# A change to a kernel

A Trainium2 kernel in Tile. Each change is traced through the code before it is run; then its result is given, and at the end why.

## The inputs

From the reference program:

~~~python
D_MODEL = 1024
BATCH = 1
SEQ = 256
DEPTH = 2
DEC_BATCH = 1
DEC_SEQ = 2048
PAST_LEN = 512
GRID_W = 64
N_MIXERS = 2
N_CONV_LAYERS = (DEPTH + 1) // 2
N_NA_LAYERS = DEPTH // 2
CONV_WIDTH = D_MODEL
CONV_K = 31
N_HEADS = 16
HEAD_DIM = D_MODEL // N_HEADS
NA_WIDTH = N_HEADS * HEAD_DIM
NA_ROW_WIN = 8
NA_COL_WIN = 16
Q_BLOCK = 128
EPS = 1e-6
NEG_INF = -1e30
kernel_name = 'hybrid_conv_natten_prefix_dit_step'
_drawn_inputs = setup_inputs
def setup_inputs(seed: int = 0) -> dict:
    key = jax.random.key(seed)
    ks = jax.random.split(key, 20)
    f32 = jnp.float32
    nrm = lambda k, shape, s: jax.random.normal(k, shape, f32) * s
    return {
        'x_prompt': nrm(ks[0], (BATCH, SEQ, D_MODEL), 1.0),
        'x_sample': nrm(ks[1], (DEC_BATCH, DEC_SEQ, D_MODEL), 1.0),
        'c': nrm(ks[2], (DEC_BATCH, D_MODEL), 1.0),
        'cache_k': nrm(ks[3], (DEC_BATCH, N_NA_LAYERS, PAST_LEN, N_HEADS, HEAD_DIM), 1.0),
        'cache_v': nrm(ks[4], (DEC_BATCH, N_NA_LAYERS, PAST_LEN, N_HEADS, HEAD_DIM), 1.0),
        'c_ctx': nrm(ks[5], (D_MODEL,), 1.0),
        'norm_g': 1.0 + nrm(ks[6], (DEPTH, D_MODEL), 0.02),
        'ada_w': nrm(ks[7], (DEPTH, D_MODEL, 3 * D_MODEL), 0.5 * D_MODEL ** -0.5),
        'ada_b': nrm(ks[8], (DEPTH, 3 * D_MODEL), 0.02),
        'conv_w_in': nrm(ks[9], (N_CONV_LAYERS, D_MODEL, 3 * CONV_WIDTH), D_MODEL ** -0.5),
        'conv_dw_w': nrm(ks[10], (N_CONV_LAYERS, CONV_K, CONV_WIDTH), CONV_K ** -0.5),
        'conv_dw_b': nrm(ks[11], (N_CONV_LAYERS, CONV_WIDTH), 0.02),
        'conv_ln_g': 1.0 + nrm(ks[12], (N_CONV_LAYERS, CONV_WIDTH), 0.02),
        'conv_ln_b': nrm(ks[13], (N_CONV_LAYERS, CONV_WIDTH), 0.02),
        'conv_w_out': nrm(ks[14], (N_CONV_LAYERS, CONV_WIDTH, D_MODEL), CONV_WIDTH ** -0.5),
        'na_w_in': nrm(ks[15], (N_NA_LAYERS, D_MODEL, 4 * NA_WIDTH), D_MODEL ** -0.5),
        'na_rpb': nrm(ks[16], (N_NA_LAYERS, N_HEADS, 2 * NA_ROW_WIN - 1, 2 * NA_COL_WIN - 1), 0.1),
        'na_w_out': nrm(ks[17], (N_NA_LAYERS, NA_WIDTH, D_MODEL), NA_WIDTH ** -0.5),
        'final_g': 1.0 + nrm(ks[18], (D_MODEL,), 0.02),
    }
def setup_inputs(seed=0):
    import zlib
    import numpy as np
    out = dict(_drawn_inputs(seed))
    spreads = {}
    factors = {'cache_k': 5.229,
     'cache_v': 4.376,
     'norm_g': 2.965,
     'conv_dw_b': 8.0,
     'conv_ln_g': 8.0,
     'conv_ln_b': 8.0,
     'na_rpb': 64.0,
     'final_g': 8.202}
    for name, (base, spread) in spreads.items():
        noise = np.random.default_rng([zlib.crc32(name.encode()), seed]).standard_normal(out[name].shape)
        drawn = base * np.exp(spread * noise) if base else spread * noise
        out[name] = __import__('jax').numpy.asarray(drawn.astype(out[name].dtype))
    for name, factor in factors.items():
        out[name] = (out[name] * factor).astype(out[name].dtype)
    return out
~~~

## The kernel

This version passes the check below. Parts that the changes do not touch are left out, as marked.

~~~python
from contextlib import ExitStack
import numpy as np
import concourse.bass as bass
import concourse.tile as tile
from concourse import mybir
from concourse._compat import with_exitstack
from concourse.masks import make_identity
F32 = mybir.dt.float32
F32R = mybir.dt.float32r
BF16 = mybir.dt.bfloat16
AF = mybir.ActivationFunctionType
ALU = mybir.AluOpType
AX = mybir.AxisListType
P = 128
D = 1024
NK = D // P
NPR = 256
NSA = 2048
NTOK = NPR + NSA
TAPS = 31
HALF = TAPS // 2
GAP = NPR + HALF
VCOLS = GAP + NSA
EPS = 1e-6
NH = 16
DH = 64
GW = 64
KR = 8
KC = 16
# ... lines 30 to 32 left out
BIAS_ROWS = 15
BIAS_COLS = 48
RPB_PAD = 160
KEY_ROWS = [(0, 11), (4, 15), (12, 15), (20, 12)]
JFIRST = [0, 1, 3, 4]
JKIND = [0, 1, 1, 2]
JBIAS = [16, 8, 8, 0]
GKIND = [0, 1, 1, 2]
class Kern:
    def __init__(self, ctx, tc, io):
        self.tc, self.nc, self.io = tc, tc.nc, io
        self.ctx = ctx
        self.cp = ctx.enter_context(tc.tile_pool(name="consts", bufs=1))
        self.dr = ctx.enter_context(tc.tile_pool(name="scratch", bufs=1, space=bass.MemoryType.DRAM))
        d = lambda name, shape: self.dr.tile(shape, F32, name=name, tag=name)
        self.zc_d = d("zc_d", [D, NTOK])
        self.vc_d = d("vc_d", [D, VCOLS])
        self.x1_d = d("x1_d", [NTOK, D])
# ... lines 51 to 57 stand in the diff
        self.gate_d = d("gate_d", [2, 2, D])
        self.rpb_d = d("rpb_d", [NH, P, BIAS_ROWS, BIAS_COLS])
    def round_pool(self, out, src):
        self.nc.gpsimd.tensor_scalar(out=out, in0=src, scalar1=1.0, scalar2=1.0, op0=ALU.mult, op1=ALU.mult)
    def rest_pool(self, lo, src, hi):
        self.nc.gpsimd.tensor_tensor(out=lo, in0=src, in1=hi.bitcast(F32), op=ALU.subtract)
    def rest_dve(self, lo, src, hi):
        self.nc.vector.tensor_tensor(out=lo, in0=src, in1=hi.bitcast(F32), op=ALU.subtract)
    def t4(self, dt, name, shape=None):
        return self.sp.tile(shape or [P, NK, P], dt, tag="t4", name=name)
    def st(self, dt, name, shape):
        return self.sp.tile(shape, dt, tag="st", name=name)
    def slot(self, dt, name, shape):
        return self.sp.tile(shape, dt, tag="slot", name=name)
    def mm_bank(self, name, tag="mm"):
        return self.ps.tile([P, 512], F32, tag=tag, name=name)
    def tok_rows(self, src, t0, n):
        return (self.io["x_prompt"] if src == "p" else self.io["x_sample"])[0, t0 : t0 + n, :]
    def col(self, src, t0):
        return t0 if src == "p" else NPR + t0
    def constants(self):
        nc, cp, io = self.nc, self.cp, self.io
# ... lines 80 to 82 left out
        nc.vector.memset(self.ones, 1.0 / D)
# ... lines 84 to 86 left out
        rows = self.st(F32, "vrows", [NK * len(names), P])
        for i, (nm, r) in enumerate(names):
            v = io[nm] if nm == "c_ctx" else io[nm][r]
            nc.sync.dma_start(rows[NK * i : NK * i + NK, :], v.rearrange("(k p) -> k p", p=P))
        nc.scalar.activation(rows[0 : 2 * NK, :], rows[0 : 2 * NK, :], AF.Silu)
        pt = self.mm_bank("vec_ps")
        nr = NK * len(names)
        nc.tensor.transpose(pt[:, :nr], rows, self.ident[:nr, :nr])
        self.vecs = cp.tile([P, len(names), NK], F32, tag="vecs", name="vecs")
        nc.vector.tensor_copy(self.vecs.rearrange("p a k -> p (a k)"), pt[:, :nr])
        self.cs = cp.tile([P, NK, 2], F32, tag="cs", name="cs")
        nc.vector.tensor_copy(self.cs, self.vecs[:, 0:2, :].rearrange("p g k -> p k g"))
        self.norm_g = [self.vecs[:, 2, :], self.vecs[:, 3, :]]
        self.dw_b, self.ln_g, self.ln_b = (self.vecs[:, i, :] for i in (4, 5, 6))
        wrow = self.slot(F32, "dw_rows", [TAPS, D])
        nc.sync.dma_start(wrow, io["conv_dw_w"][0])
        self.dw = cp.tile([P, NK, TAPS], F32, tag="dw", name="dw")
        pt = self.mm_bank("dw_ps")
        for k in range(NK):
            nc.tensor.transpose(pt[:, TAPS * k : TAPS * k + TAPS], wrow[:, k * P : k * P + P], self.ident[:TAPS, :TAPS])
        nc.vector.tensor_copy(self.dw.rearrange("p k t -> p (k t)"), pt[:, : NK * TAPS])
# ... lines 108 to 110 left out
    def ada_bias(self, i):
        b = self.slot(F32, f"adab{i}", [2, 3 * D])
        self.nc.sync.dma_start(b, self.io["ada_b"][i].unsqueeze(0).broadcast_to([2, 3 * D]))
        return b
    def ada_chunk(self, i, c, b):
        nc = self.nc
        w = self.slot(F32, f"adaw{i}_{c}", [P, NK, 512])
        nc.sync.dma_start(w, self.io["ada_w"][i][:, c * 512 : c * 512 + 512].rearrange("(k p) n -> p k n", p=P))
        pm = self.mm_bank(f"ada_ps{i}_{c}")
        for k in range(NK):
            nc.tensor.matmul(pm[:2, :], self.cs[:, k, :], w[:, k, :], start=k == 0, stop=k == NK - 1)
        m = self.st(F32, f"adam{i}_{c}", [2, 512])
        nc.vector.tensor_tensor(out=m, in0=pm[:2, :], in1=b[:, c * 512 : c * 512 + 512], op=ALU.add)
        return m
    def ada_cols(self, i, b):
        nc = self.nc
        for c in range(4):
            m = self.ada_chunk(i, c, b)
            pt = self.mm_bank(f"adat_ps{i}_{c}", "tr")
# ... lines 130 to 144 left out
    def spread_row(self, tile, row):
        self.nc.sync.dma_start(tile, row.unsqueeze(0).broadcast_to([P, D]))
        return tile
# ... lines 148 to 159 left out
    def modulated(self, xts, layer, g, hi, lo, c0, name, rest):
        nc = self.nc
        n = P * len(xts)
        for k in range(NK):
            pt = self.mm_bank(f"{name}_t{k}", "tr")
# ... lines 165 to 170 left out
    def hblock(self, layer, src, t0, n):
        name = f"h{layer}_{src}{t0}"
        if n == 512:
            hi, lo = (self.slot(F32R, f"{name}_{s}", [P, NK, n]) for s in ("hi", "lo"))
        else:
# ... lines 176 to 179 left out
            hi, lo = both[:, 0], both[:, 1]
# ... lines 181 to 193 left out
    def weight(self, w, c0, name):
        nc = self.nc
        raw = self.t4(F32, name + "_w")
        nc.sync.dma_start(raw, w[:, c0 : c0 + P].rearrange("(k p) n -> p k n", p=P))
        hi, lo = self.t4(F32R, name + "_wh"), self.t4(F32R, name + "_wl")
# ... lines 199 to 202 left out
    def project(self, out, w, h):
        wh, wl = w
        hh, hl = h
# ... lines 206 to 209 left out
    def conv_in(self, chunk, blocks, during=()):
        nc, io = self.nc, self.io
# ... lines 212 to 226 left out
        for ct in range(NK):
# ... lines 228 to 241 left out
            for part in (1, 0, 2):
                prefetch()
                w = ready.pop(0)
                for src, t0, n, hi, lo in blocks:
                    pm = self.mm_bank(f"ci_ps{chunk}_{ct}_{part}_{src}{t0}")
                    self.project(pm[:, :n], w, (hi, lo))
                    dst = u[:, pos[src, t0] : pos[src, t0] + n]
# ... lines 249 to 273 left out
    def conv_ops(self, chunk, ct, u, c0, c1, v0):
        nc = self.nc
        n = c1 - c0
        nm = f"cv{chunk}_{ct}_{c0}"
        state = {}
        def side():
            acc = self.up.tile([P, n], F32, tag="side", name=nm + "_p", bufs=4)
# ... lines 281 to 297 left out
            v = self.up.tile([P, n], F32, tag="side", name=nm + "_v", bufs=4)
# ... lines 299 to 302 left out
    def conv_norm(self, src, t0, early=False):
        nc = self.nc
        nm = f"ln_{src}{t0}"
        if early:
            work = lambda t: self.t4(F32, nm + t)
            bank = lambda t: self.mm_bank(nm + t, "tr")
        else:
            work = lambda t: self.xp.tile([P, NK, P], F32, tag="ln", name=nm + t, bufs=4)
            bank = lambda t: self.pc.tile([P, 512], F32, tag="ln", name=nm + t, bufs=2)
# ... lines 312 to 322 left out
        pm = bank("_mu")[:, :P]
# ... lines 324 to 327 left out
        pv = bank("_var")[:, :2]
# ... lines 329 to 342 left out
        self.round_pool(yh, v)
        self.rest_pool(yl, v, yh)
        return yh, yl
    def out_weight(self, w, name):
        nc = self.nc
        hi = [self.slot(F32R, f"{name}_h{i}", [P, NK // 2, D]) for i in range(2)]
        lo = [self.slot(F32R, f"{name}_l{i}", [P, NK // 2, D]) for i in range(2)]
        for k in range(NK):
            raw = self.t4(F32, f"{name}_raw{k}", [P, D])
            nc.sync.dma_start(raw, w[k * P : k * P + P, :])
            i, q = divmod(k, NK // 2)
            nc.scalar.copy(hi[i][:, q, :], raw)
            self.rest_pool(lo[i][:, q, :], raw, hi[i][:, q, :])
        return [hi[k // 4][:, k % 4, :] for k in range(NK)], [lo[k // 4][:, k % 4, :] for k in range(NK)]
    def conv_out(self, w, blocks, prepare, ready):
# ... lines 358 to 360 left out
        todo = [(src, t0 + s) for src, t0, n in blocks for s in range(0, n, P)][len(ready) :]
        def prefetch():
            if todo:
                ready.append(self.conv_norm(*todo.pop(0)))
        while len(ready) < 2:
            prefetch()
        for src, t0, n in blocks:
            if prepare:
                b = self.hblock(1, src, t0, n)
                res.append(b)
            g = 0 if src == "p" else 1
            for s in range(0, n, 256):
                xts = []
                for u in range(2):
# ... lines 375 to 377 left out
                    xt = self.t4(F32, f"x1_{src}{a}", [P, D])
                    nc.sync.dma_start(xt, self.tok_rows(src, a, P))
                    for h in range(2):
                        cs = slice(h * 512, h * 512 + 512)
                        pm = self.mm_bank(f"co_{src}{a}_{h}")
                        for k in range(NK):
                            nc.tensor.matmul(pm, yh[:, k, :], wh[k][:, cs], start=k == 0, stop=False)
                            nc.tensor.matmul(pm, yh[:, k, :], wl[k][:, cs], start=False, stop=False)
                            nc.tensor.matmul(pm, yl[:, k, :], wh[k][:, cs], start=False, stop=k == NK - 1)
                        o = self.st(F32, f"co_o{src}{a}_{h}", [P, 512])
                        with self.tc.high_priority():
                            nc.vector.tensor_tensor(out=o, in0=pm, in1=self.gate[g][:, cs], op=ALU.mult)
                        nc.vector.tensor_tensor(out=xt[:, cs], in0=xt[:, cs], in1=o, op=ALU.add)
                    c = self.col(src, a)
                    nc.sync.dma_start(self.x1_d[c : c + P, :], xt)
                    if prepare:
                        xts.append(self.unit_rms(xt, f"n1_{src}{a}"))
                if prepare:
                    self.modulated(xts, 1, g, b[3], b[4], s, f"m1_{src}{t0 + s}", self.rest_dve)
        return res
    def layer1_block(self, src, t0, n):
        nc = self.nc
        b = self.hblock(1, src, t0, n)
        for s in range(0, n, 256):
            xts = []
            for u in range(2):
                a = t0 + s + u * P
                xt = self.xp.tile([P, D], F32, tag="ln", name=f"x1r_{src}{a}", bufs=4)
                c = self.col(src, a)
                nc.sync.dma_start(xt, self.x1_d[c : c + P, :])
                xts.append(self.unit_rms(xt, f"n1_{src}{a}"))
            self.modulated(xts, 1, 0 if src == "p" else 1, b[3], b[4], s, f"m1_{src}{t0 + s}", self.rest_dve)
        return b
    def spread_bias(self):
        src = self.io["rpb_pad"]
        nr, ncl = 2 * KR - 1, 2 * KC - 1
        for qr in range(8):
            for qc in range(16):
# ... lines 416 to 424 stand in the diff
                nm = f"wv{c}_{q}_{blocks[0][:2]}"
                raw = self.t4(F32, nm + "_raw", [P, NK // 2, 256])
                r0 = q * (D // 2)
                c0 = 2 * D + c * 256
                nc.sync.dma_start(raw, w_in[r0 : r0 + D // 2, c0 : c0 + 256].rearrange("(k p) n -> p k n", p=P))
                hi, lo = (self.t4(F32R, f"{nm}_{t}", [P, NK // 2, 256]) for t in ("h", "l"))
                with self.tc.high_priority():
                    nc.scalar.copy(hi, raw)
                    self.rest_pool(lo, raw, hi)
                wh += [hi[:, k, :] for k in range(NK // 2)]
                wl += [lo[:, k, :] for k in range(NK // 2)]
            for src, t0, n, hi, lo in blocks:
                for s in range(0, n, P):
                    pm = self.mm_bank(f"v_ps{c}_{src}{t0 + s}")[:, :256]
                    for k in range(NK):
                        h = hi[:, k, s : s + P]
# ... lines 441 to 457 stand in the diff
                    self.project(pm, w, (hi, lo))
                    a = self.col(src, t0)
                    if part == 1:
                        self.keys(ct, src, t0, n, pm, nm)
                        continue
                    f = self.st(F32, nm + "_f", [P, n])
                    if part == 3:
                        with self.tc.high_priority():
                            nc.scalar.activation(f, pm, AF.Silu)
                        nc.sync.dma_start(self.zn_d[rows, a : a + n], f)
                        continue
                    fo, po = f, pm
                    if src == "s":
                        fo = f.rearrange("p (j r c) -> p r j c", j=4, c=16)
                        po = pm.rearrange("p (r j c) -> p r j c", j=4, c=16)
                    with self.tc.high_priority():
                        nc.scalar.activation(fo, po, AF.Copy, scale=DH ** -0.5)
                    fh, fl = (self.st(F32R, f"{nm}_{s}", [P, n]) for s in ("h", "l"))
                    self.round_pool(fh, f)
# ... lines 477 to 482 stand in the diff
        if src == "p" or n == 512:
            nc.sync.dma_start(dst[rows, a : a + n], f)
            return
        g0 = self.col(src, t0 // 512 * 512)
        r0 = t0 % 512 // GW
        nr = n // GW
        d = dst[rows, g0 : g0 + 512].rearrange("p (j r c) -> p j (r c)", j=4, c=16)[:, :, r0 * 16 : (r0 + nr) * 16]
        nc.sync.dma_start(d, f.rearrange("p (j x) -> p j x", j=4))
    def keys(self, ct, src, t0, n, pm, nm):
        nc = self.nc
        kh, kl = (self.st(F32R, f"{nm}_{s}", [P, n]) for s in ("h", "l"))
        if src == "p":
            f = self.st(F32, nm + "_f", [P, n])
            nc.scalar.copy(f, pm)
            self.round_pool(kh, f)
            self.rest_pool(kl, f, kh)
            pt = self.mm_bank(nm + "_t", "tr")
            for u in range(n // P):
                nc.tensor.transpose(pt[:, u * P : u * P + P], f[:, u * P : u * P + P], self.ident)
            o = self.st(F32, nm + "_o", [P, n])
            nc.vector.tensor_copy(o, pt[:, :n])
            nk = self.io["new_cache_k"][0, 0].rearrange("(u t) h d -> t u (h d)", t=P)
            nc.sync.dma_start(nk[:, :, ct * P : ct * P + P], o.rearrange("p (u c) -> p u c", c=P))
        else:
            nc.scalar.copy(kh, pm)
            self.rest_dve(kl, pm, kh)
        a = self.col(src, t0)
        self.store_keys(self.ks_d, ct, a, n, kh, kl)
    def store_keys(self, dst, ct, a, n, kh, kl):
        for i in range(2):
            h = 2 * ct + i
            sl = slice(i * DH, i * DH + DH)
            self.nc.sync.dma_start(dst[h, i, :, a : a + n], kh[sl, :].bitcast(F32))
            self.nc.sync.dma_start(dst[h, 1 - i, :, a : a + n], kl[sl, :].bitcast(F32))
    def context_keys(self):
        nc, io = self.nc, self.io
        src = io["cache_k"][0, 0].rearrange("(u t) h d -> u t (h d)", t=P)
        rows = []
        for u in range(NCTX // P):
            t = self.t4(F32, f"ck{u}", [P, D])
            nc.sync.dma_start(t, src[u])
            rows.append(t)
        for ct in range(NK):
            pt = self.mm_bank(f"ck_t{ct}", "tr")
            for u, t in enumerate(rows):
                nc.tensor.transpose(pt[:, u * P : u * P + P], t[:, ct * P : ct * P + P], self.ident)
            kh, kl = (self.st(F32R, f"ck_{s}{ct}", [P, NCTX]) for s in ("h", "l"))
            nc.scalar.copy(kh, pt)
            self.rest_dve(kl, pt, kh)
            self.store_keys(self.kc_d, ct, 0, NCTX, kh, kl)
    def phase1(self):
        tc = self.tc
        with ExitStack() as c:
            self.sp = Tagged(c.enter_context(tc.tile_pool(name="sp", bufs=1)), {"slot": 7, "t4": 10, "st": 7})
            self.sm = c.enter_context(tc.tile_pool(name="sm", bufs=3))
            self.ps = c.enter_context(tc.tile_pool(name="ps", bufs=2, space=bass.MemoryType.PSUM))
            with tc.tile_pool(name="convp", bufs=2) as self.up, tc.tile_pool(name="acc", bufs=2, space=bass.MemoryType.PSUM) as self.pc:
# ... lines 540 to 544 left out
                self.gate = [self.spread_row(self.t4(F32, f"gate0_{g}", [P, D]), self.gate_d[0, g]) for g in range(2)]
                B = []
                self.conv_in(0, A, {ct: lambda t=t: B.append(self.layer0_block("s", t, 512)) for ct, t in ((4, 1024),)})
                with tc.high_priority():
                    B.append(self.layer0_block("s", 1536, 512))
                ready = []
                self.conv_in(1, B, {7: lambda: ready.extend(self.conv_norm("p", t, True) for t in (0, P))})
            with tc.tile_pool(name="extra", bufs=1) as self.xp, tc.tile_pool(name="lnps", bufs=1, space=bass.MemoryType.PSUM) as self.pc:
                b = self.ada_bias(1)
                self.ada_cols(1, b)
                self.ada_gate(1, b)
                self.spread_bias()
                self.context_keys()
                w = self.out_weight(self.io["conv_w_out"][0], "co")
                h = self.conv_out(w, [("p", 0, 256), ("s", 0, 512), ("s", 512, 256)], True, ready)
# ... lines 560 to 592 stand in the diff
        nc, T = self.nc, self.T
        self.ck, self.cv = [], []
        for h in range(8 * hg, 8 * hg + 8):
            k = T("ck", [P, NCTX], F32R, f"ck{h}")
            nc.sync.dma_start(k.bitcast(F32), self.kc_d[h].rearrange("s d t -> (s d) t"))
            self.ck.append(k)
        src = self.io["cache_v"][0, 0].rearrange("(u t) h d -> u t (h d)", t=P)
# ... lines 600 to 622 stand in the diff
        nc.sync.dma_start(x, (self.x2_d if hg else self.x1_d)[rows, :])
        wh, wl = w
        yh, yl = y
        for h in range(2):
            cs = slice(h * 512, h * 512 + 512)
            pm = self.bank("mm", f"{nm}_{h}", 1)
            for k in range(4):
                a, b = yh(k)[:, c0 : c0 + P], yl(k)[:, c0 : c0 + P]
                nc.tensor.matmul(pm, a, wh[:, k, cs], start=k == 0, stop=False)
                nc.tensor.matmul(pm, a, wl[:, k, cs], start=False, stop=False)
# ... lines 633 to 639 stand in the diff
            return
        r = self.rms_scale(x, nm)
        nc.vector.scalar_tensor_tensor(out=x, in0=x, scalar=r, in1=fg, op0=ALU.mult, op1=ALU.mult)
        nc.sync.dma_start(dst, x)
    def queries(self, h, a, n, nm):
        nc, T = self.nc, self.T
        q = T("qh", [P, n], F32R, nm + "_qh")
        src = self.qh_d[h * DH : h * DH + DH, a : a + n]
        for i in range(2):
            nc.sync.dma_start(q[i * DH : i * DH + DH, :].bitcast(F32), src)
        return q
    def scores(self, out, q, ql, k, odd):
        half = slice(DH, P) if odd else slice(0, DH)
        self.nc.tensor.matmul(out, q, k, start=True, stop=False)
        self.nc.tensor.matmul(out, ql[half], k[half], start=False, stop=True)
    def head_out(self, o, of, odd, n, nm):
        nc = self.nc
        own, other = (slice(DH, P), slice(0, DH)) if odd else (slice(0, DH), slice(DH, P))
        t = self.T("st", [P, n], F32, nm + "_t")
        nc.scalar.copy(t[own], o[other, :n])
        nc.vector.tensor_tensor(out=of[own], in0=o[own, :n], in1=t[own], op=ALU.add)
    def prompt_attention(self, hg):
        nc, T = self.nc, self.T
        ys = []
        for pr in range(4):
            ct = 4 * hg + pr
# ... lines 666 to 680 stand in the diff
                S = self.bank("S", nm + "_S", 2, 1024)
                for u in range(2):
                    cs = slice(u * P, u * P + P)
                    self.scores(S[:, u * NPR : u * NPR + NPR], q[:, cs], ql[:, cs], k, b)
                m = self.sm.tile([P, 4], F32, tag="m", name=nm + "_m")
                nc.vector.tensor_reduce(out=m[:, 0:2], in_=S[:, :512].rearrange("p (u k) -> p u k", u=2), axis=AX.X, op=ALU.max, negate=True)
                p = T("p", [P, 2, NPR], F32, nm + "_p")
                for u in range(2):
                    nc.scalar.activation(p[:, u], S[:, u * NPR : u * NPR + NPR], AF.Exp, bias=m[:, u : u + 1], accum_out=m[:, 2 + u : 3 + u])
                nc.vector.reciprocal(m[:, 2:4], m[:, 2:4])
                t = self.bank("T", nm + "_T", 2)
                for u in range(2):
                    nc.gpsimd.tensor_scalar(out=p[:, u], in0=p[:, u], scalar1=m[:, 2 + u : 3 + u], scalar2=1.0, op0=ALU.mult, op1=ALU.mult)
                    for kc in range(2):
                        nc.tensor.transpose(t[:, (2 * kc + u) * P : (2 * kc + u + 1) * P], p[:, u, kc * P : kc * P + P], self.ident)
                pt = T("pt", [P, 2, 2, NPR], F32R, nm + "_pt")
                flat = pt.rearrange("p s k q -> p s (k q)")
                nc.scalar.copy(flat[:, 0], t)
                self.rest_dve(flat[:, 1], t, flat[:, 0])
                o = self.bank("O", nm + "_O", 1)
                for s in range(2):
                    for kc in range(2):
                        nc.tensor.matmul(o[:, :NPR], v[:, kc].rearrange("p s d -> p (s d)"), pt[:, s, kc], start=s + kc == 0, stop=s + kc == 2)
                self.head_out(o, of, b, NPR, nm)
            sz = T("st", [P, NPR], F32, f"pa{ct}_z")
            nc.sync.dma_start(sz, self.zn_d[rows, 0:NPR])
            nc.vector.tensor_tensor(out=of, in0=of, in1=sz, op=ALU.mult)
            if pr % 2 == 0:
                ys.append(tuple(T("y", [P, 2, NPR], F32R, f"pa{ct}_y{t}") for t in ("h", "l")))
            yh, yl = ys[-1]
            self.round_pool(yh[:, pr % 2], of)
            self.rest_pool(yl[:, pr % 2], of, yh[:, pr % 2])
        return (lambda k: ys[k // 2][0][:, k % 2]), (lambda k: ys[k // 2][1][:, k % 2])
    def sample_attention(self, hg, G):
        nc, T = self.nc, self.T
# ... lines 716 to 725 stand in the diff
            rows = slice(ct * P, ct * P + P)
            ql = T("ql", [P, 512], F32R, f"sa{G}_{ct}_ql")
            nc.sync.dma_start(ql.bitcast(F32), self.ql_d[rows, a0 : a0 + 512])
            of = T("st", [P, 2, 2, P], F32, f"sa{G}_{ct}_of")
# ... lines 730 to 763 stand in the diff
            nc.sync.dma_start(sz, self.zn_d[rows, a0 : a0 + 512])
            zv = sz.rearrange("p (r j c) -> p j r c", j=4, c=16)
            for j in range(4):
                ov = of[:, j // 2, 1 - j % 2].rearrange("p (r c) -> p r c", c=16)
                nc.vector.tensor_tensor(out=zv[:, j], in0=ov, in1=zv[:, j], op=ALU.mult)
            if pr % 2 == 0:
                ys.append(tuple(T("y", [P, 2, 512], F32R, f"sa{G}_{ct}_y{t}") for t in ("h", "l")))
            yh, yl = ys[-1]
            self.round_pool(yh[:, pr % 2], sz)
            self.rest_pool(yl[:, pr % 2], sz, yh[:, pr % 2])
        return (lambda k: ys[k // 2][0][:, k % 2]), (lambda k: ys[k // 2][1][:, k % 2])
    def unit(self, h, b, j, q, ql, kv, bm, nl, R, pt, jj, nm):
        nc, T = self.nc, self.T
        cs = slice(j * P, j * P + P)
        S = self.bank("S", nm + "_S", 2, 1024)
        loc = S[:, 512 : 512 + nl]
        kw = kv[:, :, 8 * JFIRST[j] : 8 * JFIRST[j] + 32].rearrange("p r (a c) -> p a r c", c=8)
        self.scores(S[:, :512], q[:, cs], ql[:, cs], self.ck[h % 8], b)
        self.scores(loc, q[:, cs], ql[:, cs], kw, b)
        m = self.sm.tile([P, 4], F32, tag="m", name=nm + "_m")
        nc.vector.tensor_reduce(out=m[:, 0:1], in_=S[:, :512], axis=AX.X, op=ALU.max)
        nc.vector.tensor_tensor_reduce(loc, loc, bm[:, :nl], 1.0, m[:, 0:1], ALU.add, ALU.max, accum_out=m[:, 1:2])
        nc.vector.tensor_scalar(out=m[:, 2:3], in0=m[:, 1:2], scalar1=-1.0, scalar2=None, op0=ALU.mult)
        p = T("p", [P, 1024], F32, nm + "_p")
        n = 512 + nl
        nc.scalar.activation(p[:, :n], S[:, :n], AF.Exp, bias=m[:, 2:3], accum_out=m[:, 3:4])
        nc.vector.reciprocal(m[:, 3:4], m[:, 3:4])
        nc.gpsimd.tensor_scalar(out=p[:, :n], in0=p[:, :n], scalar1=m[:, 3:4], scalar2=1.0, op0=ALU.mult, op1=ALU.mult)
        for part, w in ((0, P), (1, 8 * R)):
            t = self.bank("T", f"{nm}_T{part}", 2)
            for c in range(4):
                a = 512 * part + c * w
                nc.tensor.transpose(t[:w, c * P : c * P + P], p[:, a : a + w], self.ident)
            at = 1 - jj if part == 0 else jj
            tv = t[:w].rearrange("p (c q) -> p c q", c=4)
            nc.scalar.copy(pt[:w, 0, part, :, at], tv)
            self.rest_dve(pt[:w, 1, part, :, at], tv, pt[:w, 0, part, :, at])
    def values(self, h, b, pair, pt, v, R, o):
        nc = self.nc
        o = o[:, pair * 256 : pair * 256 + 256]
        c0 = JFIRST[2 * pair]
        w = 8 * R
        hh = h % 8
# ... lines 807 to 813 stand in the diff
                dst = o[:, P:] if c == 0 else o[:, :P] if c == 4 else o
                nc.tensor.matmul(dst, v[:w, c0 + c].rearrange("p s d -> p (s d)"), loc[:, lo:hi], start=False, stop=s == 1 and c == 3)
class Tagged:
    def __init__(self, pool, bufs):
        self.pool, self.bufs = pool, bufs
    def tile(self, shape, dt, tag, name):
        return self.pool.tile(shape, dt, tag=tag, name=name, bufs=self.bufs[tag])
def neighbourhood_masks():
    out = np.zeros((3, P, 3, 480), np.float32)
    q = np.arange(P)
    for gk, G in enumerate((0, 1, 3)):
        r0, R = KEY_ROWS[G]
        rs = np.clip(8 * G + q // 16 - KR // 2, 0, NSA // GW - KR)
        row = r0 + np.arange(R)
        ok_r = (row >= rs[:, None]) & (row < rs[:, None] + KR)
        for jk, j in enumerate((0, 1, 3)):
            cs = np.clip(16 * j + q % 16 - KC // 2, 0, GW - KC)
            col = 8 * JFIRST[j] + np.arange(32)
            ok_c = (col >= cs[:, None]) & (col < cs[:, None] + KC)
            ok = ok_c.reshape(P, 4, 1, 8) & ok_r.reshape(P, 1, R, 1)
            out[gk, :, jk, : 32 * R] = np.where(ok, 0.0, NEG).reshape(P, -1)
    return out
def layout(inputs):
    pad = np.zeros(RPB_PAD, np.float32)
    return {
        "rpb_pad": np.concatenate([pad, np.asarray(inputs["na_rpb"]).reshape(-1), pad]),
        "nb_mask": neighbourhood_masks(),
# ... lines 841 to 843 left out
_OUTS = [("y_prompt", (1, NPR, D)), ("y_sample", (1, NSA, D)), ("new_cache_k", (1, 1, NPR, NH, DH)), ("new_cache_v", (1, 1, NPR, NH, DH))]
@with_exitstack
def step_kernel(ctx, tc, io):
    k = Kern(ctx, tc, io)
    k.phase1()
    k.phase2()
def kernel(**inputs):
    import concourse.bacc as bacc
    from concourse.bass_utils import run_bass_kernel_spmd
# ... lines 853 to 855 left out
    io = {n[3:]: nc.dram_tensor(n, a.shape, mybir.dt.from_np(a.dtype), kind="ExternalInput").ap() for n, a in arrays.items()}
    for n, shape in _OUTS:
        io[n] = nc.dram_tensor(f"out_{n}", shape, F32, kind="ExternalOutput").ap()
    with tile.TileContext(nc, schedule_with_timeline_sim=True) as tc:
        step_kernel(tc, io)
    r = run_bass_kernel_spmd(nc, [arrays], core_ids=[0])
    return tuple(r.results[0][f"out_{n}"] for n, _ in _OUTS)
~~~

## The check

Each version is built for the chip and then run in the instruction-level simulator with its race detector on. The run must end, and the outputs must be finite and agree with the reference within bounds. A version can fail by a data race, a semaphore race, a deadlock, NaN or inf, wrong values, a read of memory that it has not written, or a refusal by the build. The simulator fills memory that was never written with NaN and refuses most reads of bytes that still belong to an earlier tile. Tile gives a tile its slot at its first write; tiles of one tag take their slots in the order in which the code first writes them, while other ready work may be reordered; a deadlock over slots is found when the kernel is built.

## Change 1, to the kernel above

~~~diff
--- before.py
+++ after.py
@@ -51,7 +51,9 @@
         self.qh_d = d("qh_d", [D, NTOK])
         self.ql_d = d("ql_d", [D, NTOK])
         self.ks_d = d("ks_d", [NH, 2, DH, NTOK])
-        self.v_d = d("v_d", [NTOK, D])
+        self.vp_d = d("vp_d", [NPR, NH, 2, DH])
+        self.vs_d = d("vs_d", [8, NSA // GW, 8, NH, 2, DH])
+        self.bm_d = d("bm_d", [NH, 3, P, 3, 480])
         self.zn_d = d("zn_d", [D, NTOK])
         self.kc_d = d("kc_d", [NH, 2, DH, NCTX])
         self.x2_d = d("x2_d", [NTOK, D])
@@ -416,9 +418,10 @@
                 off = RPB_PAD + (KR - 1 - 4 - qr) * ncl + KC - 1 - 16 - qc
                 ap = bass.AP(src.tensor, src.offset + off, [[nr * ncl, NH], [ncl, BIAS_ROWS], [1, BIAS_COLS]])
                 self.nc.sync.dma_start(self.rpb_d[:, qr * 16 + qc], ap)
-    def na_in(self, blocks):
+    def na_in(self, blocks, side=()):
         nc, io = self.nc, self.io
         w_in = io["na_w_in"][0]
+        side = iter(side)
         for c in range(D // 256):
             wh, wl = [], []
             for q in range(2):
@@ -441,17 +444,13 @@
                         nc.tensor.matmul(pm, h, wh[k], start=k == 0, stop=False)
                         nc.tensor.matmul(pm, h, wl[k], start=False, stop=False)
                         nc.tensor.matmul(pm, lo[:, k, s : s + P], wh[k], start=False, stop=k == NK - 1)
-                    v = self.st(F32, f"v{c}_{src}{t0 + s}", [P, 256])
-                    nc.scalar.copy(v, pm)
-                    a = self.col(src, t0 + s)
-                    nc.sync.dma_start(self.v_d[a : a + P, c * 256 : c * 256 + 256], v)
-                    if src == "p":
-                        nv = io["new_cache_v"][0, 0].rearrange("t h d -> t (h d)")
-                        nc.sync.dma_start(nv[t0 + s : t0 + s + P, c * 256 : c * 256 + 256], v)
+                    self.store_values(c, src, t0 + s, pm)
+                next(side, None)
         for ct in range(NK):
             rows = slice(ct * P, ct * P + P)
             for part in (1, 0, 3):
                 w = self.weight(w_in, part * D + ct * P, f"ni{blocks[0][:2]}_{ct}_{part}")
+                next(side, None)
                 for src, t0, n, hi, lo in blocks:
                     nm = f"ni_{ct}_{part}_{src}{t0}"
                     pm = self.mm_bank(nm)[:, :n]
@@ -477,6 +476,48 @@
                     self.rest_pool(fl, f, fh)
                     self.store_q(self.qh_d, rows, src, t0, n, fh.bitcast(F32))
                     self.store_q(self.ql_d, rows, src, t0, n, fl.bitcast(F32))
+    def store_values(self, c, src, t0, pm):
+        nc = self.nc
+        nm = f"v{c}_{src}{t0}"
+        vt = self.st(F32R, nm, [P, 4, 2, DH])
+        pv = pm.rearrange("p (h d) -> p h d", d=DH)
+        hs = slice(4 * c, 4 * c + 4)
+        if src == "p":
+            v = self.st(F32, nm + "_f", [P, 4, DH])
+            with self.tc.high_priority():
+                nc.scalar.copy(v, pv)
+            nc.sync.dma_start(self.io["new_cache_v"][0, 0, t0 : t0 + P, hs, :], v)
+            self.round_pool(vt[:, :, 0], v)
+            self.rest_pool(vt[:, :, 1], v, vt[:, :, 0])
+            nc.sync.dma_start(self.vp_d[t0 : t0 + P, hs], vt.bitcast(F32))
+            return
+        with self.tc.high_priority():
+            nc.scalar.copy(vt[:, :, 0], pv)
+            self.rest_dve(vt[:, :, 1], pv, vt[:, :, 0])
+        for i in range(P // GW):
+            sl = slice(i * GW, i * GW + GW)
+            nc.sync.dma_start(self.vs_d[:, t0 // GW + i, :, hs], vt[sl].bitcast(F32))
+    def masked_bias(self):
+        nc = self.nc
+        work = lambda shape, name: self.xp.tile(shape, F32, tag="ln", name=name, bufs=4)
+        for gk, G in enumerate((0, 1, 3)):
+            r0, R = KEY_ROWS[G]
+            b0 = r0 - 8 * G + 4
+            view = lambda ap: ap[:, : 32 * R].rearrange("p (a r c) -> p a r c", a=4, c=8)
+            masks = []
+            for i in range(2):
+                m = work([P, 2 - i, 480], f"mask{gk}_{i}")
+                nc.sync.dma_start(m, self.io["nb_mask"][gk][:, (0, 2)[i] : (2, 3)[i], :])
+                masks += [m[:, u] for u in range(2 - i)]
+            for h in range(NH):
+                raw = work([P, BIAS_ROWS, BIAS_COLS], f"rb{gk}_{h}")
+                nc.sync.dma_start(raw, self.rpb_d[h])
+                for i, cb in enumerate((16, 8, 0)):
+                    t = self.st(F32, f"bm{gk}_{h}_{i}", [P, 480])
+                    bv = raw[:, b0 : b0 + R, cb : cb + 32].rearrange("p r (a c) -> p a r c", c=8)
+                    nc.vector.tensor_tensor(out=view(t), in0=bv, in1=view(masks[i]), op=ALU.add)
+                    nc.sync.dma_start(self.bm_d[h, gk, :, i, : 32 * R], t[:, : 32 * R])
+                yield
     def store_q(self, dst, rows, src, t0, n, f):
         nc = self.nc
         a = self.col(src, t0)
@@ -560,33 +601,30 @@
                 rest = [("s", 768, 256), ("s", 1024, 512), ("s", 1536, 512)]
                 self.conv_out(w, rest, False, [])
                 self.na_in(h)
-                self.na_in([self.layer1_block(*b) for b in rest])
+                h = [self.layer1_block(*b) for b in rest]
+                self.na_in(h, self.masked_bias())
     def phase2(self):
         tc, nc, io = self.tc, self.nc, self.io
         with ExitStack() as c:
-            bufs = {"w2": 2, "ck": 8, "cv": 4, "vl": 3, "vraw": 1, "kt": 2, "qh": 3, "ql": 2, "bias": 1, "bm": 3, "mask": 1,
-                    "p": 2, "pt": 2, "st": 6, "y": 6, "x": 2, "row": 2}
+            bufs = {"w2": 2, "ck": 8, "cv": 4, "vl": 3, "kt": 2, "qh": 3, "ql": 2, "bm": 2,
+                    "p": 3, "pt": 2, "st": 6, "y": 6, "x": 3, "row": 1}
             self.sp = Tagged(c.enter_context(tc.tile_pool(name="ap", bufs=1)), bufs)
             self.sm = c.enter_context(tc.tile_pool(name="asm", bufs=4))
             self.ps = c.enter_context(tc.tile_pool(name="aps", bufs=1, space=bass.MemoryType.PSUM))
             T = lambda tag, shape, dt, name: self.sp.tile(shape, dt, tag=tag, name=name)
             self.T = T
-            gate = self.spread_row(T("row", [P, D], F32, "gate1_s"), self.gate_d[1, 1])
             fg = self.spread_row(T("row", [P, D], F32, "final_g"), io["final_g"])
             for hg in range(2):
                 self.context(hg)
-                w = self.out_rows(hg)
-                y = self.prompt_attention(hg)
-                gp = self.spread_row(T("x", [P, D], F32, f"gate1_p{hg}"), self.gate_d[1, 0])
-                for u in range(NPR // P):
-                    dst = io["y_prompt"][0, u * P : u * P + P, :]
-                    self.out_tile(hg, w, y, u * P, gp, fg, slice(u * P, u * P + P), dst, f"p{u}")
-                for G in range(4):
-                    y = self.sample_attention(hg, G)
-                    for u in range(4):
-                        a = G * 512 + u * P
-                        dst = io["y_sample"][0, a : a + P, :]
-                        self.out_tile(hg, w, y, u * P, gate, fg, slice(NPR + a, NPR + a + P), dst, f"s{G}{u}")
+                for G in (None, 0, 1, 2, 3):
+                    if G is None or G == 0:
+                        w = self.out_rows(hg, 0 if G is None else 1)
+                    y = self.prompt_attention(hg) if G is None else self.sample_attention(hg, G)
+                    out = io["y_prompt" if G is None else "y_sample"][0]
+                    base, t0, n = (0, 0, NPR) if G is None else (NPR, G * 512, 512)
+                    for u in range(0, n, P):
+                        a = t0 + u
+                        self.out_tile(hg, w, y, u, fg, slice(base + a, base + a + P), out[a : a + P, :], f"{G}_{u}")
     def bank(self, tag, name, bufs, n=512):
         return self.ps.tile([P, n], F32, tag=tag, name=name, bufs=bufs)
     def context(self, hg):
@@ -600,23 +638,24 @@
         for u in range(NCTX // P):
             raw = T("st", [P, 8 * DH], F32, f"cvr{hg}_{u}")
             nc.sync.dma_start(raw, src[u][:, hg * 512 : hg * 512 + 512])
-            v = T("cv", [P, 4, 2, 2, DH], F32R, f"cv{hg}_{u}")
-            r = raw.rearrange("p (a b d) -> p a b d", b=2, d=DH)
-            for b in range(2):
-                self.round_pool(v[:, :, b, b], r[:, :, b])
-                self.rest_pool(v[:, :, b, 1 - b], r[:, :, b], v[:, :, b, b])
+            v = T("cv", [P, 8, 2, DH], F32R, f"cv{hg}_{u}")
+            r = raw.rearrange("p (h d) -> p h d", d=DH)
+            self.round_pool(v[:, :, 0], r)
+            self.rest_pool(v[:, :, 1], r, v[:, :, 0])
             self.cv.append(v)
-    def out_rows(self, hg):
+    def out_rows(self, hg, g):
         nc, T = self.nc, self.T
-        hi, lo = (T("w2", [P, 4, D], F32R, f"w2{t}{hg}") for t in ("h", "l"))
+        hi, lo = (T("w2", [P, 4, D], F32R, f"w2{t}{hg}{g}") for t in ("h", "l"))
+        gate = self.spread_row(T("x", [P, D], F32, f"gate1_{g}{hg}"), self.gate_d[1, g])
         for k in range(4):
-            raw = T("x", [P, D], F32, f"w2r{hg}_{k}")
+            raw = T("x", [P, D], F32, f"w2r{hg}{g}_{k}")
             r0 = (4 * hg + k) * P
             nc.sync.dma_start(raw, self.io["na_w_out"][0, r0 : r0 + P, :])
+            nc.gpsimd.tensor_tensor(out=raw, in0=raw, in1=gate, op=ALU.mult)
             nc.scalar.copy(hi[:, k, :], raw)
             self.rest_pool(lo[:, k, :], raw, hi[:, k, :])
         return hi, lo
-    def out_tile(self, hg, w, y, c0, gate, fg, rows, dst, nm):
+    def out_tile(self, hg, w, y, c0, fg, rows, dst, nm):
         nc, T = self.nc, self.T
         nm = f"o{hg}_{nm}"
         x = T("x", [P, D], F32, nm + "_x")
@@ -633,7 +672,7 @@
                 nc.tensor.matmul(pm, b, wh[:, k, cs], start=False, stop=k == 3)
             o = T("st", [P, 512], F32, f"{nm}_o{h}")
             with self.tc.high_priority():
-                nc.vector.tensor_tensor(out=o, in0=pm, in1=gate[:, cs], op=ALU.mult)
+                nc.scalar.copy(o, pm)
             nc.gpsimd.tensor_tensor(out=x[:, cs], in0=x[:, cs], in1=o, op=ALU.add)
         if hg == 0:
             nc.sync.dma_start(self.x2_d[rows, :], x)
@@ -666,15 +705,12 @@
             rows = slice(ct * P, ct * P + P)
             ql = T("ql", [P, NPR], F32R, f"pa{ct}_ql")
             nc.sync.dma_start(ql.bitcast(F32), self.ql_d[rows, 0:NPR])
-            raw = T("vraw", [P, 2, 2, DH], F32, f"pa{ct}_v")
-            nc.sync.dma_start(raw, self.v_d[0:NPR, rows].rearrange("(u t) (b d) -> t u b d", t=P, d=DH))
             of = T("st", [P, NPR], F32, f"pa{ct}_of")
             for b in range(2):
                 h = 2 * ct + b
                 nm = f"pa{h}"
                 v = T("vl", [P, 2, 2, DH], F32R, nm + "_v")
-                self.round_pool(v[:, :, b], raw[:, :, b])
-                self.rest_pool(v[:, :, 1 - b], raw[:, :, b], v[:, :, b])
+                nc.sync.dma_start(v.bitcast(F32), self.vp_d[:, h].rearrange("(u t) s d -> t u s d", t=P))
                 k = T("kt", [P, NPR], F32R, nm + "_k")
                 nc.sync.dma_start(k.bitcast(F32), self.ks_d[h][:, :, 0:NPR].rearrange("s d t -> (s d) t"))
                 q = self.queries(h, 0, NPR, nm)
@@ -716,10 +752,6 @@
         r0, R = KEY_ROWS[G]
         a0 = NPR + G * 512
         nl = 4 * R * 8
-        mask = T("mask", [P, 3, 480], F32, f"mask{hg}{G}")
-        nc.sync.dma_start(mask, self.io["nb_mask"][GKIND[G]])
-        kind = lambda ap: ap[:, :nl].rearrange("p (a r c) -> p a r c", a=4, c=8)
-        brow = r0 - 8 * G + 4
         ys = []
         for pr in range(4):
             ct = 4 * hg + pr
@@ -730,34 +762,22 @@
             for b in range(2):
                 h = 2 * ct + b
                 nm = f"sa{G}_{h}"
-                raw = T("vraw", [P, 8, DH], F32, nm + "_vr")
-                src = self.v_d[NPR + r0 * GW : NPR + (r0 + R) * GW, h * DH : h * DH + DH]
-                src = src.rearrange("(r a c) d -> a r c d", a=8, c=8)
-                for a in range(8):
-                    nc.sync.dma_start(raw[: 8 * R, a, :], src[a])
                 v = T("vl", [P, 8, 2, DH], F32R, nm + "_v")
-                vr = raw[: 8 * R]
-                self.round_pool(v[: 8 * R, :, b], vr)
-                self.rest_pool(v[: 8 * R, :, 1 - b], vr, v[: 8 * R, :, b])
+                src = self.vs_d[:, r0 : r0 + R, :, h].rearrange("a r c s d -> (r c) a (s d)")
+                nc.sync.dma_start(v[: 8 * R].rearrange("p a s d -> p a (s d)").bitcast(F32), src)
                 k = T("kt", [P, R * GW], F32R, nm + "_k")
                 ka = NPR + r0 * GW
                 nc.sync.dma_start(k.bitcast(F32), self.ks_d[h][:, :, ka : ka + R * GW].rearrange("s d t -> (s d) t"))
                 kv = k.rearrange("p (r c) -> p r c", c=GW)
                 q = self.queries(h, a0, 512, nm)
-                bias = T("bias", [P, BIAS_ROWS, BIAS_COLS], F32, nm + "_b")
-                nc.sync.dma_start(bias, self.rpb_d[h])
-                bms = []
-                for i, cb in enumerate((16, 8, 0)):
-                    bm = T("bm", [P, 480], F32, f"{nm}_bm{i}")
-                    bv = bias[:, brow : brow + R, cb : cb + 32].rearrange("p r (a c) -> p a r c", c=8)
-                    nc.gpsimd.tensor_tensor(out=kind(bm), in0=bv, in1=kind(mask[:, i]), op=ALU.add)
-                    bms.append(bm)
+                bm = T("bm", [P, 3, 480], F32, nm + "_bm")
+                nc.sync.dma_start(bm[:, :, :nl], self.bm_d[h, GKIND[G]][:, :, :nl])
                 o = self.bank("O", nm + "_O", 1)
                 for pair in range(2):
                     pt = T("pt", [P, 2, 2, 4, 2, P], F32R, f"{nm}_{pair}_pt")
                     for jj in range(2):
                         j = 2 * pair + jj
-                        self.unit(h, b, j, q, ql, kv, bms[JKIND[j]], nl, R, pt, jj, f"{nm}_{j}")
+                        self.unit(h, b, j, q, ql, kv, bm[:, JKIND[j]], nl, R, pt, jj, f"{nm}_{j}")
                     self.values(h, b, pair, pt, v, R, o)
                 self.head_out(o, of.rearrange("p a b q -> p (a b q)"), b, 512, nm)
             sz = T("st", [P, 512], F32, f"sa{G}_{ct}_z")
@@ -807,7 +827,7 @@
         for s in range(2):
             for c in range(4):
                 x = pt[:, s, 0, c].rearrange("p a q -> p (a q)")
-                nc.tensor.matmul(o, self.cv[c][:, hh // 2, b].rearrange("p s d -> p (s d)"), x, start=s + c == 0, stop=False)
+                nc.tensor.matmul(o, self.cv[c][:, hh].rearrange("p s d -> p (s d)"), x, start=s + c == 0, stop=False)
             loc = pt[:w, s, 1].rearrange("p c a q -> p (c a q)")
             for c in (0, 4, 1, 2, 3):
                 lo, hi = max(256 * c - P, 0), min(256 * c + P, 1024)
~~~

### Trace

1. Hunks in order.
- DRAM: `v_d` goes; `vp_d` [256,16,2,64], `vs_d` [8,32,8,16,2,64] and `bm_d` [16,3,128,3,480] come.
- `na_in` gains `side`, stepped by `next(side, None)` at two places; its V store becomes `store_values`.
- `store_values` (tag "st") and the generator `masked_bias` (tag "ln" of `self.xp`, tag "st") are new.
- `phase1` passes `self.masked_bias()` to the second `na_in`.
- `phase2` has new buffer counts, the loop over `(None, 0, 1, 2, 3)`, and no `gate` tile.
- `context`: `cv` keeps hi at s=0 for every head.
- `out_rows` folds the gate into the weights; `out_tile` evacuates PSUM with `nc.scalar.copy`.
- `prompt_attention` and `sample_attention` load ready values from DRAM, `sample_attention` also the biases; `values` indexes `cv` by `hh`.

2. `vp_d`: does the reader's shape match? The writer stores `vt` [128,4,2,64] to `self.vp_d[t0 : t0 + P, hs]`, for t0 = 0 and 128 and c = 0..3, so all 256 tokens and 16 heads are covered. The reader takes `self.vp_d[:, h]`, [256,2,64], as [128,2,2,64] into `v` of that shape. Writer and reader agree.

3. `vs_d`: do the token and axis orders match? Token = r*64 + a*8 + c. The writer sends `vt[sl]`, 64 partitions, to `self.vs_d[:, t0 // GW + i, :, hs]`, [8,8,4,2,64], whose first two axes run a then c, which is the partition order. The old load already paired an [8R,64] tile with an [R,8,64] DRAM view, so this split of the partition axis has a working form. The reader merges `(r c)`: the r stride is 8*16*128 and the c stride 16*128, so r is exactly 8 c-steps and the merge is valid. The sample blocks at 0, 512, 768, 1024 and 1536 cover all 32 rows.

4. Does moving hi to s=0 for odd heads break the sum? The output rows 0-63 now hold hi·p and 64-127 lo·p for both parities. `head_out` copies the other half and adds `in0=o[own, :n], in1=t[own]`, so both halves enter either way. Both `cv` and `vl` follow the same order, and addition of the two halves closes this.

5. Engines and memory in `store_values`: ScalarE and VectorE read PSUM, and GpSimd's `round_pool` and `rest_pool` read only the SBUF tiles `v` and `vt`. The Trainium skill's PSUM page bars GpSimd from PSUM; `rest_dve` is the call used on `pv`. The operands are legal. In `out_rows` the new GpSimd product has SBUF operands only.

6. Gate folding: `(y·w)*gate` per output column equals `y·(w*gate)`. The prompt uses `gate_d[1, 0]` and the samples `gate_d[1, 1]`, as before; for G = 1..3 `w` from G = 0 is kept. Two `w2` slots suffice, since the prompt tiles' matmuls precede the second `out_rows` in the code.

7. Slots. Tag "x" has three: the gate holds one, and four `raw` tiles pass through the other two. The old prompt part likewise held `gp` in one of two slots while the `x` tiles passed through the other. In "ln" two masks are held of four, and `raw` passes through two. Sizes: masks 3840 and 1920 bytes, `raw` 2880, below the existing 4096. Phase 2 space per partition: vraw -2048, bias -2880, mask -5760, bm 5760 to 11520, p +4096, x +4096, row -4096; the net is -832 bytes.

8. `masked_bias` indices: G=0 gives b0=4, R=11, ending at row 15; G=1 gives b0=0, R=15; G=3 gives b0=0, R=12. G=2 has 12-16+4=0 and R=15, so it can share kind 1. Masks 0 and 1 come from the first tile and mask 2 from the second. `t[:, : 32 * R]` is what the reader takes as `nl`.

9. Is the generator ever run to its end? It yields once per head, 3 kinds x 16 heads = 48 units, and a unit runs only when `next` is called. In the V loop `next(side, None)` stands at the depth of `for s in range(0, n, P)`, hence once per block, after the s loop. The second call has three blocks: 768/256, 1024/512 and 1536/512. So c = 0 gives calls 1-3, c = 1 calls 4-6, c = 3 calls 10-12.
In the second loop there is one call per `(ct, part)`: ct = 0 gives calls 13-15, ct = 7 calls 34-36. The total is 4*3 + 8*3 = 36.

10. Is the remainder drained anywhere? After the part loop, `na_in` ends at the `store_q` calls; the loop body is wholly printed, and no line iterates over `side` afterwards. The first `na_in(h)` gets an empty `side`. A Python generator with no further `next` emits nothing more. Units 1-16 write kind 0, 17-32 kind 1, and 33-36 kind 2 for heads 0-3. Thus `bm_d[4..15, 2]` has no writer: twelve heads are missing. Had the call been inside the s loop, there would be 10*4 + 24 = 64, enough for 48.

11. Who reads those bytes? In `sample_attention`, `nc.sync.dma_start(bm[:, :, :nl], self.bm_d[h, GKIND[G]][:, :, :nl])`. With hg = 0 and G = 3, GKIND is 2. Heads 0-3 read valid data; pr = 2, b = 0 gives h = 4 and reads `bm_d[4, 2]`, never written in this scratch tensor. hg = 1 repeats it for heads 8-15. The simulator's fill there is NaN; the next consumer is `tensor_tensor_reduce(loc, loc, bm[:, :nl], ...)`, then the Exp and y_sample. No schedule can help, because the writing instructions do not exist.

12. Weighing: layouts, folding, slots and legality close; the missing 12 units are certain on every schedule. The first event is a DMA read of DRAM scratch that nothing wrote, with NaN following from it in the scores. The forecast is a failure by a read of unwritten memory, with NaN as the other face of the same fault.

Verdict before the run: it reads memory that it has not written, or goes out of bounds (chance of passing: 3 in 100).

### Result

The version produced NaN or inf.

~~~text
NonfiniteError: bm_d_68 has 147456 nan elements, 100%
~~~

## Trying a fix

Steps 9 to 11 hold: `na_in` steps `masked_bias` 36 times for 48 units. The message's 147456 elements equal 128 * 3 * 384, one `bm` load with R = 12, hence G = 3 and kind 2; at 100% NaN it fits a wholly unwritten head such as `bm_d[4, 2]`. Draining `side` supplies the missing units for any block count.

~~~diff
--- before.py
+++ after.py
@@ -477,4 +477,6 @@
                     self.store_q(self.qh_d, rows, src, t0, n, fh.bitcast(F32))
                     self.store_q(self.ql_d, rows, src, t0, n, fl.bitcast(F32))
+        for _ in side:
+            pass
     def store_values(self, c, src, t0, pm):
         nc = self.nc
~~~

The drain runs after both loops of `na_in` and issues units 37 to 48, so kind 2 gets heads 4 to 15 before phase 2 reads them in program order. `self.xp` is still open there, and the units use the same "ln" and "st" slots one after another, with no added space. The empty `side` of the first call ends at once. What remains is a fault that the NaN hid in the second head group or in the final comparison; the printed layouts and the gate folding agree, so passing is likely. Chance of passing: 90 in 100.

The patched version passed the check.

The pass confirms that the version ends with finite, agreeing outputs once `side` is drained; the patched version was not run on a chip. The patch cures the fault, since the missing units are now issued. It gives up only part of the interleaving: the last twelve units follow both loops in code order. By the count, stepping once per s tile in the V loop would also reach every unit, with 40 + 24 = 64 calls; that was not run. No hunk was tested alone.

## Why change 1 failed

The rule comes from the code: a generator emits only the instructions that its `next` calls reach, and in the simulator scratch bytes with no writer hold the NaN fill. Before the change, `sample_attention` loaded `bias` and `mask` and built every `bm` itself ahead of its use, so no count of calls could leave a head out. A chip would be harmed (not run), because for G = 3 twelve heads would take whatever the scratch holds as their bias.

The trace in hindsight. The forecast of a failure from unwritten `bm_d` bytes was right; the verdict put the read of unwritten memory first, while the check reported the same fault as NaN, which step 12 had named as its other face. Steps 9 and 10 decided it, and step 11 followed the gap to the load for G = 3. The message places the NaN in the `bm_d` slice itself, ahead of the scores. The patched version leaves the weight folding, the `vp_d` and `vs_d` layouts and the slot counts alone and passes, so the run showed no second fault.

To carry over. When work moves into a generator stepped from other loops, count the `next` calls by their indentation against the number of yields, and look for a drain before the first read of what it writes.
